# A change to a kernel

A Trainium2 kernel in Tile. Each change is traced through the code before it is run; then its result is given, and at the end why.

## The inputs

From the reference program:

~~~python
D_MODEL = 2048
BATCH = 1
SEQ = 256
DEPTH = 1
DEC_BATCH = 8
DEC_SEQ = 8
PAST_LEN = 1024
PAGE_SIZE = 128
D_CONV = D_MODEL // 2
CONV_WIDTH = 3
HEAD_DIM = 64
N_HEADS = (D_MODEL // 2) // HEAD_DIM
N_KV_HEADS = N_HEADS // 4
GROUP = N_HEADS // N_KV_HEADS
D_ATTN = N_HEADS * HEAD_DIM
D_KV = N_KV_HEADS * HEAD_DIM
WINDOW = 128
NUM_BUCKETS = 32
MAX_DISTANCE = 128
D_FF = -(-8 * D_MODEL // (3 * 256)) * 256
EPS = 1e-6
SPLIT_SIZES = (D_CONV, D_CONV, D_CONV, D_ATTN, D_KV, D_KV, D_MODEL, D_MODEL)
D_IN_PROJ = 3 * D_CONV + D_ATTN + 2 * D_KV + 2 * D_MODEL
kernel_name = 'hybrid_shortconv_swa_sink_decoder_step'
_drawn_inputs = setup_inputs
def setup_inputs(seed: int = 0) -> dict:
    key = jax.random.key(seed)
    ks = jax.random.split(key, 20)
    f32 = jnp.float32
    wc = min(WINDOW, PAST_LEN)
    def nrm(k, shape, scale):
        return jax.random.normal(k, shape, f32) * scale
    return {
        'x_prompt': nrm(ks[0], (BATCH, SEQ, D_MODEL), 1.0),
        'x_sample': nrm(ks[1], (DEC_BATCH, DEC_SEQ, D_MODEL), 1.0),
        'cache_k': nrm(ks[2], (DEPTH, DEC_BATCH, wc, N_KV_HEADS, HEAD_DIM), 1.0),
        'cache_v': nrm(ks[3], (DEPTH, DEC_BATCH, wc, N_KV_HEADS, HEAD_DIM), 1.0),
        'state_conv': nrm(ks[4], (DEPTH, DEC_BATCH, CONV_WIDTH - 1, D_CONV), 1.0),
        'rel_bias': nrm(ks[5], (NUM_BUCKETS, N_HEADS), 0.5),
        'w_in': nrm(ks[6], (DEPTH, D_MODEL, D_IN_PROJ), D_MODEL ** -0.5),
        'w_conv': nrm(ks[7], (DEPTH, CONV_WIDTH, D_CONV), CONV_WIDTH ** -0.5),
        'w_conv_out': nrm(ks[8], (DEPTH, D_CONV, D_MODEL), D_CONV ** -0.5),
        'sinks': nrm(ks[9], (DEPTH, N_HEADS), 0.5),
        'w_attn_out': nrm(ks[10], (DEPTH, D_ATTN, D_MODEL), D_ATTN ** -0.5),
        'w_o': nrm(ks[11], (DEPTH, D_MODEL, D_MODEL), D_MODEL ** -0.5),
        'g_mix': 1.0 + nrm(ks[12], (DEPTH, D_MODEL), 0.02),
        'g_ffn': 1.0 + nrm(ks[13], (DEPTH, D_MODEL), 0.02),
        'w_gate': nrm(ks[14], (DEPTH, D_MODEL, D_FF), D_MODEL ** -0.5),
        'w_up': nrm(ks[15], (DEPTH, D_MODEL, D_FF), D_MODEL ** -0.5),
        'w_down': nrm(ks[16], (DEPTH, D_FF, D_MODEL), D_FF ** -0.5),
        'g_final': 1.0 + nrm(ks[17], (D_MODEL,), 0.02),
    }
def setup_inputs(seed=0):
    import zlib
    import numpy as np
    out = dict(_drawn_inputs(seed))
    spreads = {}
    factors = {'sinks': 8.0, 'g_ffn': 4.149, 'g_final': 2.825}
    for name, (base, spread) in spreads.items():
        noise = np.random.default_rng([zlib.crc32(name.encode()), seed]).standard_normal(out[name].shape)
        drawn = base * np.exp(spread * noise) if base else spread * noise
        out[name] = __import__('jax').numpy.asarray(drawn.astype(out[name].dtype))
    for name, factor in factors.items():
        out[name] = (out[name] * factor).astype(out[name].dtype)
    return out
~~~

## The kernel

This version passes the check below. Parts that the changes do not touch are left out, as marked.

~~~python
import math
from contextlib import ExitStack
import concourse.bass as bass
import concourse.tile as tile
from concourse import mybir
from concourse._compat import with_exitstack
F32 = mybir.dt.float32
F32R = mybir.dt.float32r
AF = mybir.ActivationFunctionType
ALU = mybir.AluOpType
AX = mybir.AxisListType
PSUM = bass.MemoryType.PSUM
D = 2048
TP, NB, TS = 256, 8, 8
T = TP + NB * TS
DC = 1024
NH, NKV, HD, GRP = 16, 4, 64, 4
DKV = NKV * HD
WIN = 128
NBK = 32
FF = 5632
EPS = 1e-6
NEG = -1.0e30
P = 128
KC = D // P
CW = 256
KT = 4
O_B, O_C, O_H, O_Q = 0, DC, 2 * DC, 3 * DC
O_GC = O_Q + NH * HD
O_GA = O_GC + D
EL = 384
VX = 16 + KC * T
LAG = 3
VW = 16
E0 = D - 512
TR = T - P
NS = 5
JS = T // NS
NP = 8
JT = T // NP
JR = P // NP
JM = 2 * JT - JR
XB = [1] * 4 + [2] * 6
LEAD_X, LEAD_C, LEAD_A, LEAD_M, LEAD_F, LEAD_L = 16, 8, 8, 24, 0, 36
LEAD_W = 4
TOK = [(0, 128), (128, 128), (256, 64)]
@with_exitstack
def hybrid_layer(ctx: ExitStack, tc: tile.TileContext, a: dict, o: list):
# ... lines 49 to 53 left out
    cst = ctx.enter_context(tc.tile_pool(name="cst", bufs=1))
    wp = ctx.enter_context(tc.tile_pool(name="wp", bufs=3))
    wk = ctx.enter_context(tc.tile_pool(name="wk", bufs=2))
    acc = ctx.enter_context(tc.tile_pool(name="acc", bufs=4, space=PSUM))
    aux_p = ExitStack()
    spare_bank = [None, 0]
    aux = [aux_p.enter_context(tc.tile_pool(name="aux", bufs=4, space=PSUM))]
    dr = ctx.enter_context(tc.tile_pool(name="dr", bufs=1, space=bass.MemoryType.DRAM))
    def ps_acc(name):
        if spare_bank[0]:
            spare_bank[1] += 1
            if spare_bank[1] % 5 == 1:
                return spare_bank[0].tile([P, 512], F32, tag="fifth", name=name)
        return acc.tile([P, 512], F32, tag="acc", name=name)
    def ps_aux(name):
        return aux[0].tile([P, 512], F32, tag="aux", name=name)
    uid = [0]
    def u(s):
        uid[0] += 1
        return f"{s}_{uid[0]}"
    def after(*marks):
        es = ExitStack()
        for m in marks:
            es.enter_context(tc.issue_after(m.ins))
        return es
    UL = TP + 2 + NB * (TS + 2)
    def tmp(tag, name):
        return wk.tile([P, UL], F32, tag=tag, name=u(name))
    def raw_tile():
        return wp.tile([P, KT, CW], F32, tag="wraw", name=u("wraw"), bufs=4)
    def placed(ap):
        return ap.rearrange("p (s j) -> p s j", s=NP)
    def turns(ap):
        return ap.rearrange("p s (i b) -> p i s b", b=4)
    def fives(ap):
        return ap.rearrange("p (s j) -> p s j", s=NS)
    def rows_in(flat, lead, step, at):
        def row(k):
            return fives(flat[:, lead:lead + NS * step])[:, :, at(k):at(k) + JS]
        return row
    def row_size(n, lead):
        return -(-(lead + NS * (n * JS + 16)) // JS) * JS
    def row_tiles(pool, names, n, lead, tiles=None):
        step = n * JS + 16
        tiles = tiles or [pool.tile([P, row_size(n, lead)], F32R, tag=n_, name=n_) for n_ in names]
        return [rows_in(t, lead, step, lambda k: k * JS) for t in tiles]
    def part_tiles():
        hi = wp.tile([P, KT, CW], F32R, tag="whi", name=u("whi"), bufs=3)
        lo = wp.tile([P, KT, CW], F32R, tag="wlo", name=u("wlo"), bufs=3)
        return hi, lo
    def split_to(hi, lo, src):
        last["hi"] = nc.scalar.activation(hi, src, AF.Copy)
        last["lo"] = nc.vector.tensor_sub(lo, src, hi.bitcast(F32))
    def load_cols(w, k0, n, c0, behind=()):
        raw = raw_tile()
        mark["load"] = nc.sync.dma_start(raw[:, :n, :], w[c0 // CW, :, k0:k0 + n, :])
        hi, lo = part_tiles()
        with after(*behind):
            split_to(hi[:, :n, :], lo[:, :n, :], raw[:, :n, :])
        return hi, lo
    def reverse(ap):
        (step, n), parts, inner = ap.ap
        return bass.AP(ap.tensor, ap.offset + (parts[1] - 1) * parts[0], [[step, n], [-parts[0], parts[1]], inner])
    walks = {"plain": lambda ap: ap, "back": lambda ap: turns(reverse(ap)), "long": lambda ap: ap.rearrange("p s (i b) -> p i s b", b=32)}
    walk = [None]
    def weigh(out, w, x, **kw):
        way = walks.get(walk[0], turns)
        walk[0] = None
        last["mm"] = nc.tensor.matmul(way(fives(out)), w, way(x), **kw)
    def once(way):
        walk[0] = way
# ... lines 125 to 128 left out
    def tick():
        if side_work[0] is not None:
            with after(*last.values()):
                next(side_work[0], None)
    def passes(order, end):
        seq, low = [], []
        for k, c in order:
            if end and low and low[-1][1] != c:
                seq, low = seq + low, []
            seq += [(k, c, 0), (k, c, 1)]
            low.append((k, c, 2))
            if len(low) > LAG:
                seq.append(low.pop(0))
        return seq + low
    def in_turn(order, wide):
        groups = [[kc for kc in order if kc[1] // wide == g] for g in range(4 // wide)]
        return [(k, c, m) for g in groups for m in range(3) for k, c in g]
    def with_rows(order, wide, k0, at):
        seq = []
        for g in range(4 // wide):
            kcs = [kc for kc in order if kc[1] // wide == g]
            his = [(*kc, 0) for kc in kcs]
            for j in (1, 0):
                his.insert(at[j], (k0 + 2 * g + j, 0, 1))
            seq += his + [(*kc, 2) for kc in kcs]
        return seq
    def down_parts():
        tiles = (wp.tile([P, KT * CW + 64], F32R, tag=t, name=u(t), bufs=3) for t in ("whi", "wlo"))
        return [t[:, LEAD_W:LEAD_W + KT * CW].rearrange("p (k n) -> p k n", k=2) for t in tiles]
    def product(load, nk, xh, xl, name, tiles=None, loaded=None):
        ps = [ps_acc(u(name)) for _ in range(2)]
        k0 = 0
        for n in tiles or [min(KT, nk - k) for k in range(0, nk, KT)]:
# ... lines 162 to 167 left out
            for k, c, i in passes(order, k0 + n == nk):
                kc = k0 + k
                w, x = ((hi, xh), (hi, xl), (lo, xh))[i]
                weigh(
                    ps[c][:, :T], w[:, k, c * P:(c + 1) * P], x(kc),
                    start=(kc == 0 and i == 0), stop=(kc == nk - 1 and i == 2),
                )
            k0 += n
# ... lines 176 to 180 left out
    def two_parts(src, tags=("ta", "tb")):
        n = src.shape[-1]
        hi, lo = (wk.tile([P, UL], F32R, tag=t, name=u("part"))[:, :n] for t in tags)
        nc.scalar.activation(hi, src, AF.Copy)
        nc.vector.tensor_sub(lo, src, hi.bitcast(F32))
        return hi, lo
    def over_partitions(out, parts):
        for i, x in enumerate(parts):
            nc.tensor.matmul(out, ones_r, x, start=i == 0, stop=i == 1)
    def flip(ap):
        *rest, (step, n) = ap.ap
        return bass.AP(ap.tensor, ap.offset + (n - 1) * step, [*rest, (-step, n)])
    def blocks_out(dst, src, name="scr"):
        scr = dr.tile(list(src.shape), F32, tag=f"scr{src.shape[1] * src.shape[2]}", name=u(name), bufs=2)
        nc.gpsimd.dma_start(scr, src)
        for b, to in enumerate(dst):
            nc.gpsimd.dma_start(to, scr[:, b].rearrange("(a i) m -> i a m", a=4))
    ident = cst.tile([P, P], F32, name="ident")
    ones = cst.tile([P, 1], F32, name="ones")
    ones_r = cst.tile([P, P], F32R, name="ones_r")
    nc.vector.memset(ones, 1.0)
    nc.vector.tensor_copy(ones_r, ones.to_broadcast([P, P]))
    st_sb = cst.tile([P, 8, 2 * NB], F32, name="st_sb")
    sink_bc = cst.tile([P, NH], F32, name="sink_bc")
    nsink = cst.tile([P, NH], F32, name="nsink")
    sink_s = cst.tile([P, 1], F32, name="sink_s")
    bias_s = cst.tile([P, WIN + TS], F32, name="bias_s")
    blk = cst.tile([64, NB], F32, name="blk")
    rb = cst.tile([P, T], F32, name="rb")
    rbsq = cst.tile([P, T], F32, name="rbsq")
    def rstd_of(ss, shape, name, pool, out=None):
        v = pool.tile(shape, F32, tag=f"rs_v{shape[1]}", name=u(name))
        nc.vector.tensor_scalar(v, ss, 1.0 / D, EPS, op0=ALU.mult, op1=ALU.add)
        return inv_root(v, shape, name, pool, out)
    def inv_root(v, shape, name, pool, out=None):
        s = pool.tile(shape, F32, tag=f"rs_s{shape[1]}", name=u(name))
        r = pool.tile(shape, F32, tag=f"rs_r{shape[1]}", name=u(name))
        last["root"] = nc.scalar.activation(s, v, AF.Sqrt)
        nc.vector.reciprocal(r, s)
        nc.vector.scalar_tensor_tensor(s, r, -0.5, r, op0=ALU.mult, op1=ALU.mult)
        nc.vector.tensor_mul(s, s, v)
        out = r if out is None else out
        last["inv"] = nc.vector.scalar_tensor_tensor(out, s, 1.5, r, op0=ALU.add, op1=ALU.mult)
        return out
    xp = ctx.enter_context(tc.tile_pool(name="xp", bufs=1))
    H_STEP = KC // 2 * JM + 16
    H_LOW = NP * H_STEP + LEAD_L
    X1 = H_LOW + KC // 2 * P + 92
    def x_tiles(name):
        return [xp.tile([P, X1], F32R, tag=t, name=f"{name}_{t}") for t in ("xh", "xl")]
    xh, xl = row_tiles(None, (), KC, LEAD_X, x_tiles("x"))
    xv = xp.tile([P, VX + 56], F32, name="xv")
    g_mix, g_ffn, wcv, g_fin = xv[:, 0:VW], xv[:, VX:VX + 16], xv[:, VX + 16:VX + 40], xv[:, VX + 40:]
    hT = xv[:, VW:VX].rearrange("p (k t) -> p k t", k=KC)
    e_scr = dr.tile([NH, EL], F32, name="e_scr")
    def in_pair(c0, name, **kw):
        return product(lambda k0, n: load_cols(w_in, k0, n, c0), KC, xh, xl, name, **kw)
    zp = ExitStack()
    zz = zp.enter_context(tc.tile_pool(name="zz", bufs=1, side="right"))
    qs = zz.tile([P, 2, NB, GRP * TS], F32, name="qs")
    kT = zz.tile([P, 2, T], F32, name="kT")
    vT = zz.tile([P, 2, T], F32, name="vT")
    vn = [zz.tile([P, DKV], F32, name=f"vn{t}") for t in range(3)]
    xacc = zz.tile([P, T], F32, name="xacc")
    rel = zz.tile([NBK, NH], F32, name="rel")
    oh = zz.tile([NBK, WIN], F32, name="oh")
    rel_r = zz.tile([NBK, 2, NH], F32R, name="rel_r")
    oh_r = zz.tile([NBK, WIN], F32R, name="oh_r")
    sp = ExitStack()
    st = sp.enter_context(tc.tile_pool(name="st", bufs=1))
    def x_load(i, eng=nc.sync):
        c0, c1 = (VW + sum(XB[:j]) * T if 0 < j < len(XB) else j and VX + 56 for j in (i, i + 1))
        return eng.dma_start(xv[:, c0:c1], a["x_v"][:, c0:c1])
    x_load(0)
    first_w = wp.tile([P, KT // 2, 2 * DKV], F32, tag="wraw", name="first_w", bufs=4)
# ... lines 256 to 258 left out
    first_root = st.tile([P, 1], F32, name="first_root")
# ... lines 260 to 268 left out
    def x_prep(kc):
        if kc == 0:
            m1 = nc.vector.tensor_scalar(xh(kc), fives(hT[:, kc, :]), g_mix[:, kc:kc + 1], None, op0=ALU.mult)
        else:
            m1 = nc.scalar.activation(xh(kc), fives(hT[:, kc, :]), AF.Copy, scale=g_mix[:, kc:kc + 1])
        m2 = nc.vector.scalar_tensor_tensor(
            xl(kc), fives(hT[:, kc, :]), g_mix[:, kc:kc + 1], xh(kc).bitcast(F32),
            op0=ALU.mult, op1=ALU.subtract,
        )
        mark[kc] = (m1, m2)
    CK = 2 * DKV
    pairs = {0: first_w}
    def load_kv(k0, n):
        if k0 - k0 % 2 not in pairs:
            pairs[k0] = wp.tile([P, KT // 2, CK], F32, tag="wraw", name=u("wraw"), bufs=4)
        raw = pairs[k0 - k0 % 2][:, k0 % 2:]
        if k0 == 0:
            with after(behind):
                nc.scalar.activation(first_root, ones, AF.Sqrt)
        else:
            nc.sync.dma_start(raw[:, :n, :], w_kv[0, :, k0:k0 + n, :])
        hi = wp.tile([P, KT // 2, CK], F32R, tag="whi", name=u("whi"), bufs=3)
        lo = wp.tile([P, KT // 2, CK], F32R, tag="wlo", name=u("wlo"), bufs=3)
        with after(*mark[k0]):
            if k0 == 0:
                for c0, c1 in ((0, P), (P, CW), (CW, CK)):
                    last["hi"] = nc.scalar.activation(hi[:, 0, c0:c1], raw[:, 0, c0:c1], AF.Copy)
                last["lo"] = nc.vector.tensor_sub(lo[:, 0, :], raw[:, 0, :], hi[:, 0, :].bitcast(F32))
            elif k0 == 4:
                for k in range(n):
                    split_to(hi[:, k, :], lo[:, k, :], raw[:, k, :])
            else:
                split_to(hi[:, :n, :], lo[:, :n, :], raw[:, :n, :])
        return hi, lo
    def kv_product(tiles, x_after):
        ps = [ps_acc(u("kv")) for _ in range(4)]
        k0 = 0
        x_prep(0)
        for i, n in enumerate(tiles):
            if k0 in (1, 4, 6):
                once("plain")
            hi, lo = load_kv(k0, n)
            if i == 0:
                x_prep(1)
            for b in x_after.get(i, ()):
                x_load(b)
            order = [(k, c) for k in range(n) for c in range(4)]
            if k0 + n == KC:
                order.sort(key=lambda kc: kc[1])
            seq = passes(order, k0 + n == KC)
            if i == 0:
                seq.sort(key=lambda kcm: kcm[2])
            for k, c, m in seq:
                kc = k0 + k
                if k0 and (k, c, m) == (0, 3 if n > 1 else 1, 0) and k0 + n < KC:
                    for kk in range(tiles[i + 1]):
                        x_prep(k0 + n + kk)
                    tick()
                w, x = ((hi, xh), (hi, xl), (lo, xh))[m]
                weigh(
                    ps[c][:, :T], w[:, k, c * P:(c + 1) * P], x(kc),
                    start=(kc == 0 and m == 0), stop=(kc == KC - 1 and m == 2),
                )
            k0 += n
            if i == 0:
                tick()
        return ps
    sk = a["sinks"]
    gate = st.tile([P, 1], F32, name="gate")
    def small_loads():
        behind = nc.gpsimd.tensor_copy(gate, xh(7)[:, 0, 0:1].bitcast(F32))
        with after(behind):
            nc.gpsimd.dma_start(rel, a["rel_bias"])
            nc.gpsimd.dma_start(oh, a["c_onehot"])
            nc.gpsimd.dma_start(sink_bc, sk[0].partition_broadcast(P))
            nc.gpsimd.dma_start(sink_s, bass.AP(sk.tensor, sk.offset, [[1, NH], [0, TS], [1, 1]]))
            nc.gpsimd.dma_start(st_sb, a["state_t"])
            nc.gpsimd.dma_start(blk, a["c_block"])
    def squares(*chunks):
        for k in chunks:
            t = tmp("t" + "abcd"[k % 4], "sq")[:, :T] if k else xacc
            nc.scalar.activation(t, hT[:, k, :], AF.Square)
            if k:
                nc.vector.tensor_add(xacc, xacc, t)
    def start_rest():
        yield
        squares(0)
        yield
        squares(1)
        yield
        squares(2)
        yield
        squares(3)
        for k in range(4, 12, 2):
            yield
            if k == 6:
                small_loads()
            squares(k, k + 1)
    side_work[0] = start_rest()
    ps_kv = kv_product([1] * 4 + [2] * 6, {i: (i + 1,) for i in range(1, 9)})
    for _ in side_work[0]:
        pass
    for c in range(2):
        nc.scalar.activation(kT[:, c, :], ps_kv[c][:, :T], AF.Copy)
    for c in range(2):
        nc.scalar.activation(vT[:, c, :], ps_kv[2 + c][:, :T], AF.Copy)
    sp.close()
    class spare:
        @staticmethod
        def tile(shape, dtype, tag, name):
            return tmp({"v": "tb", "s": "tc", "r": "td"}[tag[3]], name)[:, :shape[1]]
    def first_norm():
        squares(12, 13, 14, 15)
        nc.vector.tensor_scalar(nsink, sink_bc, -1.0, None, op0=ALU.mult)
        e_sb = pr.tile([P, 2, 2 * WIN], F32, tag="w", name="e_sb", bufs=1).rearrange("p g k -> p (g k)")[:NH, :EL]
        nc.vector.memset(e_sb, NEG)
        parts = two_parts(xacc)
        nc.vector.tensor_copy(oh_r, oh)
        nc.scalar.activation(rel_r[:, 0], rel, AF.Copy)
        nc.vector.tensor_sub(rel_r[:, 1], rel, rel_r[:, 0].bitcast(F32))
        yield
        prb, pe_ = ps_aux("prb"), ps_aux("pe_")
        for i in range(2):
            nc.tensor.matmul(pe_[:NH, :WIN], rel_r[:, i], oh_r, start=i == 0, stop=i == 1)
        over_partitions(prb[:, :T], parts)
        rstd_of(prb[:, :T], [P, T], "r1", spare, out=rb)
        for z in (vT, kT):
            for c in range(2):
                nc.vector.tensor_mul(z[:, c, :], z[:, c, :], rb)
        nc.vector.tensor_mul(rbsq, rb, rb)
        nc.vector.tensor_copy(e_sb[:, WIN - 1:2 * WIN - 1], pe_[:NH, :WIN])
        nc.gpsimd.dma_start(e_scr, e_sb)
        nc.gpsimd.dma_start(
            bias_s, bass.AP(e_scr.tensor, e_scr.offset + WIN - TS, [[EL, NH], [1, TS], [1, WIN + TS]])
        )
        for _ in range(3):
            yield
    yp = ExitStack()
    yy = yp.enter_context(tc.tile_pool(name="yy", bufs=1))
    cv_h, cv_l = row_tiles(yy, ("cv_h", "cv_l"), 8, LEAD_C)
    at_row = 2 * NS * JS + JS
    at_t = yy.tile([P, LEAD_A + 8 * at_row + 16], F32R, name="at_t")
    def at_rows(part):
        return [rows_in(at_t, LEAD_A + ch * at_row, 2 * JS + 16, lambda _: part * JS)(0) for ch in range(8)]
    at_h, at_l = (rows.__getitem__ for rows in (at_rows(0), at_rows(1)))
    g18 = yy.tile([P, 8, 2 + 2 * NB], F32, name="g18")
    pr_p = ExitStack()
    pr = pr_p.enter_context(tc.tile_pool(name="pr", bufs=1, side="right"))
    k2 = pr.tile([P, NKV, 2, TP], F32R, name="k2")
    k2h, k2l = k2[:, :, 0], k2[:, :, 1]
    sides = pr.tile([P, 2, WIN], F32, name="sides")
    nc.gpsimd.memset(sides, 1.0)
    nc.gpsimd.affine_select(
        out=sides[:, 0], in_=sides[:, 0], compare_op=ALU.is_ge, fill=0.0, base=-1, pattern=[[-1, WIN]],
        channel_multiplier=1,
    )
    nc.gpsimd.tensor_tensor(sides[:, 1], sides[:, 1], sides[:, 0], op=ALU.subtract)
    def q2(ch, par):
        o = LEAD_A + ch * at_row + par * TP
        return at_t[:, o:o + TP]
    def kv_natural():
        x1, x2 = (
            pr.tile([P, 4, 4 * 32], F32, tag="pT", name=u("x"), bufs=5).rearrange("p a b -> p (a b)")[:, :512].rearrange(
                "p (b m) -> p b m", m=64
            ) for _ in range(2)
        )
        def turned(x, src):
            nc.vector.transpose(
                x.rearrange("p b (j f) -> p j b f", j=2), src.rearrange("p j (b t) -> p j b t", t=32)
            )
        turned(x1, vT[:, :, 0:TP])
        turned(x2[:, 0:6], kT[:, :, P:T])
        turned(x2[:, 6:8], vT[:, :, TP:T])
        yield
        kn = [pr.tile([P, 4, WIN], F32, tag="s", name=u("kn"), bufs=2).rearrange("p g k -> p (g k)") for _ in range(2)]
        rows = [x.rearrange("p (a m) -> p a m", m=64) for x in (*vn, *(x[:, DKV:] for x in kn))]
        part = lambda t, b: rows[t][32 * b:32 * b + 32]
        blocks_out([part(t, b) for t in range(2) for b in range(4)], x1)
        blocks_out([*(part(3, b) for b in range(4)), *(part(t, b) for t in (4, 2) for b in range(2))], x2)
        yield
        yield
        for t, tn in ((0, P), (1, TS * NB)):
            nc.gpsimd.tensor_copy(
                kn[t][:tn, :DKV].rearrange("p (j a f) -> p a j f", j=2, a=4),
                kn[t][:tn, DKV:].rearrange("p (a j f) -> p a j f", j=2, a=4),
            )
        nc.gpsimd.dma_start(nk_p[0, 0].rearrange("t h d -> t (h d)"), kn[0][:, :DKV])
        nc.gpsimd.dma_start(nv_p[0, 0].rearrange("t h d -> t (h d)"), vn[1])
        for dst, s in ((nk_s, kn[1][:, :DKV]), (nv_s, vn[2])):
            nc.gpsimd.dma_start(
                dst[0, :, WIN - TS:WIN].rearrange("b t h d -> b t (h d)"), s[:TS * NB, :]
            )
    def cache_shift():
        for b in range(0, NB, 2):
            for dst, src in ((nk_s, a["cache_k"]), (nv_s, a["cache_v"])):
                with after(mark["load"]):
                    nc.sync.dma_start(
                        dst[0, b:b + 2, 0:WIN - TS].rearrange("b t h d -> t b (h d)"),
                        src[0, b:b + 2, TS:WIN].rearrange("b t h d -> t b (h d)"),
                    )
                yield
    def bias_load(kv, gp):
        bias = pr.tile([P, 2, 2 * WIN], F32, tag="bias", name=u("bias"), bufs=2)
        nc.gpsimd.dma_start(
            bias,
            bass.AP(
                e_scr.tensor, e_scr.offset + (kv * GRP + gp * 2) * EL, [[1, P], [EL, 2], [1, 2 * WIN]]
            ),
        )
        return bias
    def prompt_scores(kv, gp, bias):
        j, par = kv // 2, kv % 2
        s = pr.tile([P, 4, WIN], F32, tag="s", name=u("s"), bufs=2)
# ... lines 482 to 492 left out
        w = pr.tile([P, 2, 2 * WIN], F32, tag="w", name=u("w"), bufs=1)
# ... lines 494 to 499 left out
    def prompt_softmax(kv, gp, s):
        h0 = kv * GRP + gp * 2
        mx = wk.tile([P, 2, 2], F32, tag="mx", name=u("mx"))
        den = wk.tile([P, 2, 2], F32, tag="den", name=u("den"))
        es = wk.tile([P, 2, 2], F32, tag="es", name=u("es"))
# ... lines 505 to 517 left out
    def prompt_norm(n, s, den, es):
# ... lines 519 to 522 left out
        x = pr.tile([P, 4 * WIN], F32, tag="x", name=u("x"), bufs=1) if n % 2 else vT.rearrange("p c t -> p (c t)")
# ... lines 524 to 527 left out
        pt = pr.tile([P, 4, 4 * 32], F32, tag="pT", name=u("pT"), bufs=5)
        blocks_out([pt[32 * b:32 * b + 32] for b in range(4)], x)
        return pt
    def prompt_sides(n, pt):
        last2 = pt[:, :, 64:].rearrange("p a (g j) -> p a g j", g=2)
        if n % 4 < 2:
            pm = pr.tile([P, 4, 64], F32, tag="pm", name=u("pm"), bufs=2)
        else:
            pm = kT[:, n % 2, 0:TP].rearrange("p (a m) -> p a m", a=4)
        parts = [
            sides[:, b].rearrange("p (a j) -> p a j", a=4).unsqueeze(2).to_broadcast([P, 4, 2, 32]) for b in range(2)
        ]
        nc.vector.tensor_mul(pm.rearrange("p a (g j) -> p a g j", g=2), last2, parts[1])
        nc.vector.tensor_mul(last2, last2, parts[0])
        return pt[:, :, 0:64], pt[:, :, 64:], pm
# ... lines 543 to 557 left out
    def two_to(dh, dl, src):
        nc.scalar.activation(dh, src, AF.Copy)
        nc.vector.tensor_sub(dl, src, dh.bitcast(F32))
    def prompt_attention():
# ... lines 562 to 564 left out
        for i in range(len(units) + 3):
# ... lines 566 to 575 left out
            yield
            if i >= 4 and i % 4 == 2:
                for n in (i - 5, i - 3):
                    kv, gp = units[n]
# ... lines 580 to 585 left out
    def sample_attention(sm):
        kf = sm.tile([P, NB, 2, W2], F32, name="kf")
        for h in range(0, NB, 2):
            nc.gpsimd.dma_start(kf[:, h:h + 2, :, 0:WIN], a["cache_kt"][:, h:h + 2])
        s = sm.tile([P, NB, W2], F32, name="s_s")
# ... lines 591 to 596 left out
        for base in range(0, NB, 3):
            ps = ps_aux(u("pss"))
            n = min(3, NB - base)
            for b in range(base, base + n):
# ... lines 601 to 615 left out
        def vals(b):
            cv = sm.tile([P, DKV], F32, tag="ckv", name=u("cv"), bufs=8)
            nc.gpsimd.dma_start(cv, a["cache_v"][0, b].rearrange("t h d -> t (h d)"))
            return cv
        cvs = {b: vals(b) for b in range(NB)}
        mx = wk.tile([P, NB], F32, tag="smx", name="smx")
        den = wk.tile([P, NB], F32, tag="sden", name="sden")
        es = wk.tile([P, NB], F32, tag="ses", name="ses")
# ... lines 624 to 637 left out
        pn = sm.tile([P, NB, TS], F32, name="pnew")
# ... lines 639 to 642 left out
        pns = sm.tile([64, 4, 32], F32, name="pns")
        ptw = sm.tile([P, NKV, NB * 32], F32, name="ptw")
# ... lines 645 to 655 left out
        ptn = sm.tile([64, NB, P], F32, name="ptn")
# ... lines 657 to 689 left out
    def keys_twice():
        for kv in range(NKV):
            j, r0 = kv // 2, kv % 2 * 64
            src = kT[r0:r0 + 64, j, 0:TP]
            for o0 in (r0, 64 - r0):
                nc.scalar.activation(k2h[o0:o0 + 64, kv, :], src, AF.Copy)
            for o0 in (r0, 64 - r0):
                nc.vector.tensor_sub(k2l[o0:o0 + 64, kv, :], src, k2h[r0:r0 + 64, kv, :].bitcast(F32))
            yield
    def kv_work():
        yield from first_norm()
        yield from kv_natural()
        yield
        yield from keys_twice()
    def attention():
        yield from prompt_attention()
        pr_p.close()
        with tc.tile_pool(name="sm", bufs=1, side="right") as sm:
            yield from sample_attention(sm)
    def q_out(j, gp, ps):
        for c in range(2):
            g = gp * 2 + c
            t = tmp("ta", "qt")[:, :TP]
            nc.vector.scalar_tensor_tensor(t, ps[c][:, :TP], HD ** -0.5, rb[:, :TP], op0=ALU.mult, op1=ALU.mult)
            for par in range(2):
# ... lines 715 to 723 left out
    for j in range(2):
        for gp in range(2):
            if (j, gp) == (1, 0):
                once("plain")
            ps = in_pair(O_Q + (j * 2 + gp) * CW, "q")
            pending.append(lambda j=j, gp=gp, ps=ps: q_out(j, gp, ps))
    side_work[0] = attention()
    for cp in range(4):
        c_sb = []
        ps = in_pair(O_C + cp * CW, "C")
        for c in range(2):
            t = tmp("ta", "csb")
            nc.vector.tensor_mul(t[:, :T], ps[c][:, :T], rbsq)
            c_sb.append(t)
        ps = in_pair(O_H + cp * CW, "H")
        conv = []
        for c in range(2):
            ch = cp * 2 + c
            ue = tmp("tb", "ue")
            us = ue[:, TP + 2:UL].rearrange("p (b t) -> p b t", b=NB)
            nc.gpsimd.memset(ue[:, 0:2], 0.0)
# ... lines 745 to 751 left out
            nc.gpsimd.tensor_copy(g18[:, ch, 2:].rearrange("p (b j) -> p b j", b=NB), us[:, :, TS:])
            cv = tmp("tc", "cv")
            n = UL - 2
            nc.scalar.activation(cv[:, :n], ue[:, 0:n], AF.Copy, scale=wcv[:, ch:ch + 1])
# ... lines 756 to 762 left out
            nc.gpsimd.tensor_tensor(cs, cs, rb[:, TP:T].rearrange("p (b t) -> p b t", b=NB), op=ALU.mult)
            conv.append((cv, cs))
        ps = in_pair(O_B + cp * CW, "B")
        for c in range(2):
            ch = cp * 2 + c
            cv, cs = conv[c]
            t = tmp("td", "bc")
            nc.vector.tensor_mul(t[:, :TP], ps[c][:, :TP], cv[:, :TP])
            nc.vector.tensor_mul(
# ... lines 772 to 780 left out
    mm = mp_.enter_context(tc.tile_pool(name="mm", bufs=1, side="right"))
    m_h, m_l = row_tiles(mm, ("m_h", "m_l"), KC, LEAD_M)
    def conv_state():
        nc.gpsimd.dma_start(ncv, g18)
        yield
        yield from cache_shift()
    side_work[0] = conv_state()
    for mp in range(8):
        c0 = mp * CW
        sg = {}
        for nm, off, tag in (("gc", O_GC, "ta"), ("ga", O_GA, "tb")):
            ps = in_pair(off + c0, nm)
            for c in range(2):
                t = tmp(tag, nm)[:, :T]
                nc.vector.tensor_mul(t, ps[c][:, :T], rb)
                nc.scalar.activation(t, t, AF.Sigmoid)
# ... lines 797 to 812 left out
    hp = ctx.enter_context(tc.tile_pool(name="hp", bufs=1))
    hacc = hp.tile([P, T], F32, name="hacc")
    rb2 = placed(hp.tile([P, T + 56], F32, name="rb2")[:, 0:T])
    hx = x_tiles("h")
    def h_move(k):
        j = k % (KC // 2)
        return placed(hx[k // (KC // 2)][:, 0:NP * H_STEP])[:, :, j * JM:(j + 1) * JM]
    def h_low(k):
        o = H_LOW + k % (KC // 2) * P
        return hx[k // (KC // 2)][:, o:o + P]
    def parts_of(row):
        return placed(row[:, 0:P]), placed(row[:, P:])
    def h_parts(k):
        return parts_of(hT[:, k, :])
    later = []
    def h_rows(k):
        row, g = h_move(k), g_ffn[:, k:k + 1]
        for src, hi, lo in zip(
            h_parts(k), (row[:, :, 0:JR], row[:, :, JR:JT]), (placed(h_low(k)), row[:, :, JT:])
        ):
            last["hi"] = nc.scalar.activation(hi, src, AF.Copy, scale=g)
            last["lo"] = nc.vector.scalar_tensor_tensor(lo, src, g, hi.bitcast(F32), op0=ALU.mult, op1=ALU.subtract)
    for mp in range(8):
# ... lines 836 to 840 left out
        for c in range(2):
            k = mp * 2 + c
            nc.vector.tensor_add(hT[:, k, :], ps[c][:, :T], hT[:, k, :])
            if k == 0:
                nc.gpsimd.tensor_tensor(hacc, hT[:, k, :], hT[:, k, :], op=ALU.mult)
            else:
                t = tmp("tc", "sq")[:, :T]
                nc.gpsimd.tensor_tensor(t, hT[:, k, :], hT[:, k, :], op=ALU.mult)
                nc.gpsimd.tensor_tensor(hacc, hacc, t, op=ALU.add)
            if mp < 7:
                pending.append(lambda k=k: h_rows(k))
            else:
                later.append((1 + c, lambda k=k: h_rows(k)))
    mp_.close()
    aux_p.close()
    spare_bank[0] = ctx.enter_context(tc.tile_pool(name="fifth", bufs=1, space=PSUM))
    aux[0] = ctx.enter_context(tc.tile_pool(name="aux2", bufs=2, space=PSUM))
    row_p = ctx.enter_context(tc.tile_pool(name="row_p", bufs=1, space=PSUM))
    rowacc = row_p.tile([P, 512], F32, name="rowacc")
    fp = ctx.enter_context(tc.tile_pool(name="fp", bufs=1))
    op = ctx.enter_context(tc.tile_pool(name="op", bufs=1))
    FH = (28, 16)
    A_ALL = NP * (FH[0] * JM + 32) + LEAD_L + FH[0] * P
    ylow = op.tile([P, E0], F32, name="ylow")
    def a_rows(half):
        nf = FH[half]
        groups = 4 if half else 2
        per = nf // groups
        step = per * JM + 16
        flat = fp.tile([P, LEAD_F + A_ALL + 32], F32R, tag="at", name=u("a_t"))[:, LEAD_F:]
        ends = [groups * NP * step + LEAD_L + i * nf * P for i in range(3)]
        def move(k):
            g = k // per * NP * step
            return placed(flat[:, g:g + NP * step])[:, :, k % per * JM:(k % per + 1) * JM]
        low, first = (lambda k, e=e: flat[:, e + k * P:e + (k + 1) * P] for e in ends[:2])
        return move, low, first, flat[:, ends[2]:] if half else None
    def walked(hi):
        rows = placed(fp.tile([P, NP * (2 * 64 + 16)], F32R, tag="walk", name=u("walk"), bufs=2))[:, :, 0:128]
        last["hi"] = nc.scalar.activation(
            rows.rearrange("p s (k j) -> p k s j", k=2), hi.bitcast(F32).rearrange("p k (s j) -> p k s j", s=NP), AF.Copy
        )
        return [rows[:, :, k * 64:k * 64 + 64] for k in range(2)]
# ... lines 883 to 888 left out
    def prepare(n):
        while len(ready) < n:
            w, k = next(pairs_of, (None, 0))
            if w is None:
                return
            raw = wp.tile([P, 2, 512], F32, tag="wraw", name=u("wraw"), bufs=4)
            nc.sync.dma_start(raw, w[:, k:k + 2, :])
            hi, lo = down_parts()
            with after(*(last[n] for n in ("taken",) if n in last)):
                split_to(hi, lo, raw)
            ready.append((hi, lo, walked(hi)))
    def by_four(name, nk, move, low_of, low, low_stop=True):
        ps = [ps_acc(u(name)) for _ in range(4)]
        sets = [[k] for k in range(0, nk, 2)]
        sets[-2:] = [sets[-2] + sets[-1]]
        for i, k0s in enumerate(sets):
            prepare(2)
            parts, walks_of = {}, {}
            for k0 in k0s:
                hi, lo, rows = ready.pop(0)
                for j in range(2):
                    walks_of[k0 + j] = rows[j]
                    parts[k0 + j] = (hi[:, j, :], lo[:, j, :])
            end = i == len(sets) - 1
            order = [(k, c) for k in parts for c in range(4)]
            if end or i == 0:
                order.sort(key=lambda kc: kc[1])
            for at, (k, c, m) in enumerate(with_rows(order, 2 if end else 4, k0s[0], (4, 8))):
                if end and at == 18:
                    prepare(1)
                cs = slice(c * P, (c + 1) * P)
                if m == 0:
                    nc.tensor.matmul(
                        turns(placed(ps[c])), parts[k][0][:, cs], turns(move(k)), start=k == 0, stop=False
                    )
                elif m == 1:
                    nc.tensor.matmul(
                        turns(placed(low)), low_of(k), turns(walks_of[k]), start=k == 0, stop=k == nk - 1 and low_stop
                    )
                elif m == 2:
                    last["mm"] = nc.tensor.matmul(
                        turns(placed(ps[c])[:, :, 0:JT]), parts[k][1][:, cs], turns(move(k)[:, :, 0:JT]),
                        start=False, stop=k == nk - 1,
                    )
            while later and later[0][0] <= i:
                with after(last["lo"], last["hi"], last["mm"]):
                    later.pop(0)[1]()
            if pending and (end or i == 3):
                with after(last["lo"], last["hi"], last["mm"]):
                    pending.pop(0)()
        return ps
    def down(half, c0):
        low = ps_aux(u("dl")) if c0 < E0 else rowacc
        ps = by_four("dn", FH[half], a_move, a_low, low, c0 < E0)
        mark["out"] = []
        for c in range(4):
            k = c0 // P + c
            got, (first, rest) = placed(ps[c]), h_parts(k)
            nc.vector.tensor_add(first, first, got[:, :, 0:JR])
            nc.vector.tensor_add(rest, rest, got[:, :, JR:JT])
            mark["out"].append(nc.vector.tensor_add(rest, rest, got[:, :, JT:]))
        if c0 < E0:
            ys = ylow[:, c0:c0 + 512].rearrange("p (a c f) -> p c a f", a=4, c=4)
            got = low.rearrange("p (c a f) -> p c a f", a=4, c=4)
            if half == 0:
                nc.scalar.activation(ys, got, AF.Copy)
            else:
                nc.vector.tensor_add(ys, got, ys)
    for half in range(2):
        f0 = 0 if half == 0 else FH[0]
        nf = FH[half]
        a_move, a_low, a_first, free = a_rows(half)
        def taken(ps, tags):
            got = []
            for c in range(4):
                t = placed(tmp(tags[c // 2], "go")[:, :T])
                nc.vector.tensor_copy(t, placed(ps[c])[:, :, 0:JT])
                last["taken"] = nc.vector.tensor_add(t[:, :, JR:], t[:, :, JR:], placed(ps[c])[:, :, JT:])
                got.append(t)
            return got
        def low_turned(low):
            x = op.tile([P, 512], F32, tag="jk", name=u("jk")).rearrange("p (b m) -> p b m", b=4)
            nc.vector.transpose(
                x.rearrange("p b (c t) -> p c b t", c=4), low.rearrange("p (c b f) -> p c b f", c=4, b=4)
            )
            blocks_out([x[32 * b:32 * b + 32] for b in range(4)], x)
            return x.rearrange("p a (c h j) -> p c a h j", c=4, h=2)
        def add_low(t, x, c):
            first = t[:, :, 0:JR].rearrange("p (a h) j -> p a h j", a=4)
            nc.vector.tensor_add(first, first, x[:, c])
        def gate_done(c, t, x):
            add_low(t, x, c)
            t2 = placed(tmp("tb", "sg")[:, :T])
            nc.vector.tensor_mul(t, t, rb2)
            last["sig"] = last["hi"] = nc.scalar.activation(t2, t, AF.Sigmoid)
            nc.vector.tensor_mul(t, t, t2)
            last["lo"] = nc.vector.tensor_mul(t, t, rb2)
        def up_done(c, t, x, f, g):
            add_low(t, x, c)
            nc.vector.tensor_mul(t, t, g)
            row = a_move(f)
            last["hi"] = nc.scalar.activation(row[:, :, 0:JT], t, AF.Copy)
            nc.vector.tensor_sub(row[:, :, JT:], t[:, :, JR:], row[:, :, JR:JT].bitcast(F32))
            last["lo"] = nc.vector.tensor_sub(placed(a_low(f)), t[:, :, 0:JR], row[:, :, 0:JR].bitcast(F32))
            if half == 1:
                nc.scalar.activation(placed(a_first(f)), t[:, :, 0:JR], AF.Copy)
        def four(do, at=(3, 4, 5, 6)):
            later.extend((at[c], lambda c=c: do(c)) for c in range(4))
        for f in range(0, nf, 4):
            low = ps_aux(u("gl"))
            ps = by_four("fg", KC, h_move, h_low, low)
            if half == 0 and f == 0:
                pss = ps_aux("pss2")
                over_partitions(pss[:, :T], two_parts(hacc, ("tc", "td")))
                r2 = rstd_of(pss[:, :T], [P, T], "r2", spare)
                for to, part in zip((rb2[:, :, 0:JR], rb2[:, :, JR:]), parts_of(r2)):
                    nc.vector.tensor_copy(to, part)
            gs, x = taken(ps, ("ta", "td")), low_turned(low)
            four(lambda c, gs=gs, x=x: gate_done(c, gs[c], x))
            low = ps_aux(u("ul"))
            ps = by_four("fu", KC, h_move, h_low, low)
            us, x = taken(ps, ("tb", "tc")), low_turned(low)
            four(
                lambda c, f=f, gs=gs, us=us, x=x: up_done(c, us[c], x, f + c, gs[c]),
                (3, 3, 4, 4) if half and f + 4 == nf else (3, 4, 5, 6),
            )
        if half == 1:
            ya = xp.tile([P, 2, D], F32, tag="xh", name="ya")
            y0, gfb = ya[:, 0, :], ya[:, 1, :]
            nc.gpsimd.dma_start(gfb, a["g_final"].partition_broadcast(P))
            ssf = op.tile([P, 5], F32, name="ssf")
            yacc = op.tile([P, TR], F32, name="yacc")
            def row_squares(i, src):
                jk = op.tile([P, 512], F32, tag="jk", name=u("jk"))
                nc.scalar.activation(
                    jk[:, :src.shape[-1]], src, AF.Square, scale=D ** -0.5, accum_out=ssf[:, i:i + 1]
                )
            turned = {}
            def rows_turned(c0):
                x = op.tile([P, 512], F32, tag="jk", name=u("jk")).rearrange("p (b m) -> p b m", b=4)
                nc.vector.transpose(
                    x.rearrange("p b (c f) -> p c b f", c=4),
                    hT[:, c0 // P:c0 // P + 4, 0:P].rearrange("p c (b t) -> p c b t", b=4),
                )
                blocks_out([x[32 * b:32 * b + 32] for b in range(4)], x)
                turned[c0] = x.rearrange("p b m -> p (b m)")
            def rows_of(c0):
                y = y0[:, c0:c0 + 512]
                nc.gpsimd.tensor_tensor(y, turned.pop(c0), ylow[:, c0:c0 + 512], op=ALU.add)
                row_squares(c0 // 512, y)
                nc.gpsimd.tensor_tensor(y, y, gfb[:, c0:c0 + 512], op=ALU.mult)
            def rest_square(k):
                sq = tmp("td", "sq")[:, :TR] if k else yacc
                nc.scalar.activation(sq, hT[:, k, P:T], AF.Square)
                return sq
            def rest_factor(k):
                rest = hT[:, k, P:T]
                last["hi"] = nc.scalar.activation(rest, rest, AF.Copy, scale=g_fin[:, k:k + 1])
            def rest_of(chunks):
                for k in chunks:
                    sq = rest_square(k)
                    if k:
                        nc.vector.tensor_add(yacc, yacc, sq)
                    rest_factor(k)
            warm = op.tile([P, 1], F32, name="warm")
            eps = op.tile([P, 1], F32, name="eps")
            nc.vector.memset(eps, EPS)
            nc.vector.memset(ssf[:, 3:4], EPS)
            with after(last["sig"]):
                nc.scalar.activation(warm, ones, AF.Abs_reciprocal_sqrt)
        for c0 in range(0, D if half == 0 else E0, 512):
            down(half, c0)
            if half == 1:
                with after(mark["out"][-1]):
                    rows_turned(c0)
                pending.append(lambda c0=c0: rest_of(range(c0 // P, c0 // P + 4)))
                pending.append(lambda c0=c0: rows_of(c0))
    nf = FH[1]
    es = slice(E0, D)
    held = []
    more = xp.tile([P, 5 * KT * CW + 64], F32R, tag="xl", name="more")
    blocks = [
        t[:, o + i * KT * CW:o + (i + 1) * KT * CW].rearrange("p (k n) -> p k n", k=2)
        for t, o in ((free, 0), (more, 36)) for i in range(5)
    ]
    for j in range(nf // 2):
        raw = wp.tile([P, 2, 512], F32, tag="wraw", name=u("wraw"), bufs=4)
        nc.sync.dma_start(raw, w_d[E0 // 512, :, FH[0] + 2 * j:FH[0] + 2 * j + 2, :])
        if j < 5:
            hi, lo = blocks[2 * j:2 * j + 2]
        else:
            hi, lo = down_parts()
        with after(*(mark["out"][j:j + 1] if j == 2 else mark["out"][3:] if j > 2 else ())):
            split_to(hi, lo, raw)
        held += [(hi[:, i, :], lo[:, i, :]) for i in range(2)]
    ps = [ps_acc(u("dn")) for _ in range(4)]
    sets = [(k, k + 1) for k in range(0, nf, 2)]
    sets[-2:] = [sets[-2] + sets[-1]]
    for i, ks in enumerate(sets):
        end = i == len(sets) - 1
        order = [(k, c) for k in ks for c in range(4)]
        if end or i == 0:
            order.sort(key=lambda kc: kc[1])
        for k, c, m in in_turn(order, 1 if end else 4):
            cs = slice(c * P, (c + 1) * P)
            if m == 0:
                nc.tensor.matmul(
                    turns(placed(ps[c])[:, :, JR:]), held[k][0][:, cs], turns(a_move(k)[:, :, JR:]),
                    start=k == 0, stop=k == nf - 1,
                )
            elif m == 2:
                last["mm"] = nc.tensor.matmul(
                    turns(placed(ps[c])[:, :, 0:JT]), held[k][1][:, cs], turns(a_move(k)[:, :, 0:JT]),
                    start=False, stop=k == nf - 1, skip_group_check=True,
                )
        if pending and i in (3, 5):
            with after(last["lo"], last["mm"]):
                pending.pop(0)()
    sqs = []
    for c in range(4):
        k = E0 // P + c
        got, (first, rest) = placed(ps[c]), h_parts(k)
        with after(*(last[n] for n in ("lo", "out") if n in last)):
            nc.vector.tensor_add(rest, rest, got[:, :, JR:JT])
            last["out"] = nc.vector.tensor_add(rest, rest, got[:, :, JT:])
        sqs.append(rest_square(k))
        with after(last["out"]):
            if c:
                last["out"] = nc.vector.tensor_add(yacc, yacc, sqs[c - 1])
            if c < 2:
                last["out"] = nc.vector.tensor_add(first, first, got[:, :, 0:JR])
    last["out"] = nc.vector.tensor_add(yacc, yacc, sqs[3])
    for c in (2, 3):
        first, _ = h_parts(E0 // P + c)
        nc.vector.tensor_add(first, first, placed(ps[c])[:, :, 0:JR])
    for c in range(4):
        rest_factor(E0 // P + c)
    for k in range(nf):
        for m, x in enumerate((a_first(k), a_low(k))):
            last["mm"] = nc.tensor.matmul(rowacc, x, held[k][0], start=False, stop=k == nf - 1 and m == 1)
        if k == 3:
            with after(last["mm"]):
# ... lines 1131 to 1137 left out
    rf, v, t = (op.tile([P, TR], F32, name=n) for n in ("rf", "rv", "rt"))
# ... lines 1139 to 1150 left out
    s3, v, r = (op.tile([P, 1], F32, name=n) for n in ("s3", "vf", "rr"))
    with after(*ahead):
        nc.vector.tensor_reduce(s3, ssf[:, 0:4], axis=AX.X, op=ALU.add)
    row_squares(4, rowacc)
    part = ssf[:, 4:5]
    nc.scalar.activation(r, part, AF.Abs_reciprocal_sqrt, bias=s3)
    nc.vector.tensor_scalar(v, part, s3, -0.5, op0=ALU.add, op1=ALU.mult)
    nc.vector.scalar_tensor_tensor(v, r, r, v, op0=ALU.mult, op1=ALU.mult)
    nc.vector.scalar_tensor_tensor(r, v, 1.5, r, op0=ALU.add, op1=ALU.mult)
# ... lines 1160 to 1175 left out
_INS = ['x_v', 'cache_k', 'cache_kt', 'cache_v', 'state_t', 'rel_bias', 'w_in', 'w_kv',
        'w_conv_out', 'sinks', 'w_attn_out', 'w_o', 'w_gate', 'w_up', 'w_down', 'g_final']
_OUTS = [(P, D), (P, KC, T - P), (1, 1, WIN, NKV, HD), (1, 1, WIN, NKV, HD),
         (1, NB, WIN, NKV, HD), (1, NB, WIN, NKV, HD), (P, 8, 2 + 2 * NB)]
def _bucket(dist):
    half = NBK // 2
    if dist < half:
        return dist
    return min(half + int(math.log(dist / half) / math.log(WIN / half) * (NBK - half)), NBK - 1)
def kernel(**inputs):
    import numpy as _np
# ... lines 1187 to 1196 left out
    def by_feature(rows):
        return _np.asarray(rows).T.reshape(-1, P, rows.shape[0]).transpose(1, 0, 2)
    x = _np.concatenate([_np.asarray(inputs[n]).reshape(-1, D) for n in ("x_prompt", "x_sample")])
    vec = _np.concatenate([_np.asarray(inputs[n]).reshape(-1, P) for n in ("g_mix", "g_ffn", "w_conv", "g_final")])
# ... lines 1201 to 1203 left out
    def by_block(w, n=CW):
        return w.reshape(-1, P, w.shape[1] // n, n).transpose(2, 1, 0, 3)
    w = _np.asarray(inputs["w_in"])[0]
    heads = _np.arange(NH * HD).reshape(2, 2, 4, HD).transpose(0, 2, 1, 3).reshape(-1)
# ... lines 1208 to 1222 left out
    for name, v in [(n, inputs[n]) for n in _INS] + [("c_onehot", onehot), ("c_block", block)]:
        v = _np.ascontiguousarray(v)
        arrays[f"in_{name}_dram"] = v
        args[name] = nc.dram_tensor(f"in_{name}_dram", v.shape, _mybir.dt.from_np(v.dtype), kind="ExternalInput").ap()
    for i, shape in enumerate(_OUTS):
        outs.append(nc.dram_tensor(f"out_{i}_dram", shape, F32, kind="ExternalOutput").ap())
# ... lines 1229 to 1241 left out
~~~

## The check

Each version is built for the chip and then run in the instruction-level simulator with its race detector on. The run must end, and the outputs must be finite and agree with the reference within bounds. A version can fail by a data race, a semaphore race, a deadlock, NaN or inf, wrong values, a read of memory that it has not written, or a refusal by the build. The simulator fills memory that was never written with NaN and refuses most reads of bytes that still belong to an earlier tile. Tile gives a tile its slot at its first write; tiles of one tag take their slots in the order in which the code first writes them, while other ready work may be reordered; a deadlock over slots is found when the kernel is built.

## Change 1, to the kernel above

~~~diff
--- before.py
+++ after.py
@@ -992,6 +992,10 @@
             last["lo"] = nc.vector.tensor_sub(placed(a_low(f)), t[:, :, 0:JR], row[:, :, 0:JR].bitcast(F32))
             if half == 1:
                 nc.scalar.activation(placed(a_first(f)), t[:, :, 0:JR], AF.Copy)
+        def root_of_rows():
+            r2 = rstd_of(pss[:, :T], [P, T], "r2", spare)
+            for to, part in zip((rb2[:, :, 0:JR], rb2[:, :, JR:]), parts_of(r2)):
+                nc.vector.tensor_copy(to, part)
         def four(do, at=(3, 4, 5, 6)):
             later.extend((at[c], lambda c=c: do(c)) for c in range(4))
         for f in range(0, nf, 4):
@@ -1000,10 +1004,9 @@
             if half == 0 and f == 0:
                 pss = ps_aux("pss2")
                 over_partitions(pss[:, :T], two_parts(hacc, ("tc", "td")))
-                r2 = rstd_of(pss[:, :T], [P, T], "r2", spare)
-                for to, part in zip((rb2[:, :, 0:JR], rb2[:, :, JR:]), parts_of(r2)):
-                    nc.vector.tensor_copy(to, part)
             gs, x = taken(ps, ("ta", "td")), low_turned(low)
+            if half == 0 and f == 0:
+                later.append((0, root_of_rows))
             four(lambda c, gs=gs, x=x: gate_done(c, gs[c], x))
             low = ps_aux(u("ul"))
             ps = by_four("fu", KC, h_move, h_low, low)
~~~

### Trace

1. Hunks in diff order.
   - Hunk 1 adds `root_of_rows()`: `rstd_of(pss...)` through `spare`, then two copies into `rb2`. It touches `pss` (PSUM tag `aux`), `wk` tags `tb`, `tc`, `td`, and `rb2`.
   - Hunk 2a removes those same lines from directly after `over_partitions(...)` in the first gate block.
   - Hunk 2b, after `taken(...)` and `low_turned(low)`, appends `(0, root_of_rows)` to `later`, ahead of the four `gate_done` entries.

2. Name check. Does `root_of_rows` see `pss`? `pss = ps_aux("pss2")` is a local of `hybrid_layer`, assigned under `half == 0 and f == 0`, and the closure is called only later in that pass. The nested `r2` is local to the helper. The `def` is repeated for half 1 but is not queued there. Names resolve.

3. When does it run? `by_four("fu", KC, ...)` has `sets = [[k] for k in range(0, 16, 2)]`, 8 sets, the last two merged, so i = 0..6. After set 0, `while later and later[0][0] <= i` pops `(0, root_of_rows)`. The gates have at = 3, 4, 5, 6. Older entries, the `h_rows` with at = 1 and 2, were popped during the "fg" call. So in code order `rb2` is written before any `gate_done` reads it: a read-after-write dependency that Tile tracks. The missing-writer suspicion closes on the order of the queue.

4. PSUM. `aux2` has `bufs=2`. The first "gl" low and `pss2` fill both slots. The "ul" low is first written in the "fu" set 0 and needs the "gl" slot, whose last reader is `nc.vector.transpose` in `low_turned`, earlier in code and not dependent on the root. `pss2` lives on until `tensor_scalar(v, ss, ...)`. The next "gl" low comes at f = 4 and takes the `pss2` slot after that read. In this tag alone nothing cycles.

5. SBUF tags, `wk` with `bufs=2`. `spare.tile` maps on `tag[3]`: `rs_v320` gives `tb`, `rs_s320` gives `tc`, `rs_r320` gives `td`. First writes on `td` in the old order:
   - `lo` of `two_parts(hacc, ("tc", "td"))`;
   - `r` of `rstd_of`;
   - `gs[2]`;
   - `gs[3]`, both from `taken(ps, ("ta", "td"))`, where `tags[c // 2]` is `td` for c = 2, 3.
   There `gs[2]` replaces `lo`, freed by the ones matmul, and `gs[3]` replaces `r`, freed by the copies into `rb2`. No later tile has to be consumed first.

6. First writes on `td` in the new order: `lo`, `gs[2]`, `gs[3]`, then `r` at `nc.vector.reciprocal(r, s)`. With two slots, `gs[2]` gets the one beside `lo` and `gs[3]` gets the `lo` slot once the matmul has read it. Now `r` needs the slot of `gs[2]`. When is that freed? Its accessors are the `taken` copy and add, `gate_done(2)`, and `up_done(2)` through `nc.vector.tensor_mul(t, t, g)` with `g = gs[c]`.

7. Does any of those depend on `r`? `gate_done` does `nc.vector.tensor_mul(t, t, rb2)`, and `rb2` is written by `nc.vector.tensor_copy(to, part)` from `parts_of(r2)`, where `r2` is `r` itself, since `out` is None. So:
   - the reciprocal into `r` waits for a free `td` slot;
   - that waits for the last use of `gs[2]` (or `gs[3]`), in `up_done`;
   - `up_done` needs the product that `gate_done` wrote into `gs[2]`;
   - `gate_done` needs `rb2`, which needs `r`.
   The cycle closes on itself.

8. Can reordering break it? Tiles of one tag are first written in code order, so `r` cannot take a slot before `gs[2]` and `gs[3]`. Taking the third `td` slot would need `bufs=3`, but `tmp` calls `wk.tile` with the pool's 2. Freeing `gs[3]` instead fails likewise: `gate_done(3)` reads the same `rb2`.

9. Remaining tags. `v` on `tb` precedes the `sg` tiles of `gate_done` and is free after `tensor_mul(s, s, v)`. `s` on `tc` follows the `hi` part of `hacc`, free after its matmul; `us` takes `tb` and `tc` later. Neither adds a cycle. The `after(last["lo"], last["hi"], last["mm"])` edges point to earlier instructions only. The left-out lines 883-888 sit before `prepare`; the printed allocations already close the loop.

10. Weighing. No race, unwritten read or illegal operand was found in the moved lines: the operands are the same as before. The slot cycle on `td` holds on every schedule, since slot order follows code order. The forecast is a deadlock over slots, found when the kernel is built, at the first write of `r` in `root_of_rows`.

Verdict before the run: it deadlocks (chance of passing: 3 in 100).

### Result

The version deadlocked.

~~~text
DeadlockException: Deadlock detected!
Tile ya_14731 (needed by I-14732, InstDMACopy from kernel.py::1021) is waiting for a slot of tag 'xh' of pool 'xp' (bufs=1); all of that tag's slots are held by h_xh_6452.
Tile r2_1006_1007_7858 (needed by I-7860, InstReciprocal from kernel.py::219) is waiting for a slot of tag 'td' of pool 'wk' (bufs=2); all of that tag's slots are held by go_989_7810, go_990_7813.
Tile wraw_1067_8206 (needed by I-8207, InstDMACopy from kernel.py::895) is waiting for a slot of tag 'wraw' of pool 'wp' (bufs=4); all of that tag's slots are held by wraw_1051_8097, wraw_1055_8123, wraw_1059_8149, wraw_1063_8175.
Tile go_1043_8081 (needed by I-8082, InstTensorCopy from kernel.py::965) is waiting for a slot of tag 'tc' of pool 'wk' (bufs=2); all of that tag's slots are held by go_1042_8078, r2_1004_1005_7857.
Tile whi_1060_8151 (needed by I-8153, InstActivation from kernel.py::105) is waiting for a slot of tag 'whi' of pool 'wp' (bufs=3); all of that tag's slots are held by whi_1036_8042, whi_1052_8099, whi_1056_8125.
Tile fg_1049_8095 (needed by I-8110, InstMatmult from kernel.py::921) is waiting for a slot of tag 'fifth' of pool 'fifth' (bufs=1); all of that tag's slots are held by fu_995_7826.
Tile fg_1050_8096 (needed by I-8112, InstMatmult from kernel.py::921) is waiting for a slot of tag 'acc' of pool 'acc' (bufs=4); all of that tag's slots are held by fg_1047_8093, fg_1048_8094, fu_994_7825, fu_997_7828.
If the tiles on a line above must be live at the same time, raise bufs= for their tag or give some of them another tag.
  line 1232, in kernel: with _tile.TileContext(nc) as tc:
~~~

## Trying a fix

Steps 6 to 8 found this fault. In the message, r2_1006_1007_7858, needed by InstReciprocal, waits for `td` (bufs=2), held by go_989_7810 and go_990_7813, the tiles `gs[2]` and `gs[3]`. The repair can give only the deferred `r` a tag no gate tile holds yet; `tb` has two slots there.

~~~diff
--- before.py
+++ after.py
@@ -993,6 +993,10 @@
             if half == 1:
                 nc.scalar.activation(placed(a_first(f)), t[:, :, 0:JR], AF.Copy)
+        class late_spare:
+            @staticmethod
+            def tile(shape, dtype, tag, name):
+                return tmp({"v": "tb", "s": "tc", "r": "tb"}[tag[3]], name)[:, :shape[1]]
         def root_of_rows():
-            r2 = rstd_of(pss[:, :T], [P, T], "r2", spare)
+            r2 = rstd_of(pss[:, :T], [P, T], "r2", late_spare)
             for to, part in zip((rb2[:, :, 0:JR], rb2[:, :, JR:]), parts_of(r2)):
                 nc.vector.tensor_copy(to, part)
~~~

`v` and `r` take the two `tb` slots before any gate tile. The first `sg` waits for the multiply that reads `v`, the next for the copies into `rb2`; neither depends on a gate. `us` takes `tb` only after the gates. No buffer is added, so space is unchanged. The remaining risk is a second wait, in `tc`, `aux` or the left-out lines, that the `td` cycle hid; the printed order shows none. Chance of passing: 90 in 100.

The patched version passed the check.

The run confirms that moving the deferred `r` to `tb` ends the deadlock and that no second wait was hidden behind it; the patched version was not run on a chip. The patch cures the fault for the check, keeps the root behind the first set of "fu" and adds no buffer. Its price is that the second `sg` tile of `gate_done` waits on `tb` for the copies into `rb2`, which that gate awaits anyway.

## Why change 1 failed

The deciding rule is the check's own: slots are given at first write, in code order within a tag, and a deadlock over slots is found when the kernel is built. The kernel before the change has the same lines, but there `r` was written, and copied into `rb2`, before `gs[3]` needed its slot.

On a chip. The build stops while the instructions are being ordered, so no program exists and nothing reaches a chip.

The trace in hindsight. Steps 6 to 8 decided it, and they hold. Step 9's closing of `tb` and `tc` fits: `tc` appears in the message only where the `us` tile `go_1043_8081` waits for a slot held by `go_1042_8078` and `r2_1004_1005_7857` (the `s` tile), and the release of both waits on `r`. The patched version also rests on that step, since its `tb` has room for both `v` and `r`. The trace named no second fault, the run showed none, and no deciding step rested on left-out lines.

To carry over. When a computation is deferred past other tiles of the same tag, list that tag's first writes in the new code order against its `bufs`, and ask whether freeing the slot the deferred tile needs depends on the value it produces.
